# Mixture-of-experts loop: six cross-engine semaphores given a starting count of one, with the wait thresholds rebased

A Trainium2 kernel in raw Bass, reviewed for correctness before it was run.

## The reference

~~~python
import math
import jax, jax.numpy as jnp
from jax import lax
import numpy as np
D_MODEL = 1024
BATCH = 1
SEQ = 256
DEPTH = 1
DEC_BATCH = 8
DEC_SEQ = 1
PAST_LEN = 2048
PAGE_SIZE = 128
D_CONV = D_MODEL
CONV_W = 3
N_RET_HEADS = 4
RET_DK = D_MODEL // N_RET_HEADS
RET_DV = 2 * RET_DK
RET_QK = N_RET_HEADS * RET_DK
RET_VDIM = N_RET_HEADS * RET_DV
RET_CHUNK = 128
ROPE_BASE = 10000.0
N_EXPERTS = 32
TOP_K = 4
D_FF = D_MODEL
SWIGLU_ALPHA = 1.702
SWIGLU_LIMIT = 7.0
EXPERT_BLOCK = 128
NORM_EPS = 1e-5
SPLIT_WIDTHS = (D_CONV, D_CONV, D_CONV, RET_QK, RET_QK, RET_VDIM, RET_VDIM, D_MODEL, D_MODEL)
N_IN_COLS = sum(SPLIT_WIDTHS)
kernel_name = "hybrid_conv_retention_moe_step"
def rmsnorm(x, g):
    x32 = x.astype(jnp.float32)
    y = x32 * lax.rsqrt(jnp.mean(x32 * x32, axis=-1, keepdims=True) + NORM_EPS)
    return (y * g.astype(jnp.float32)).astype(x.dtype)
def rotary(x, pos):
    half = x.shape[-1] // 2
    inv = ROPE_BASE ** (-jnp.linspace(0.0, 1.0, half, dtype=jnp.float32))
    ang = pos.astype(jnp.float32)[:, None] * inv[None, :]
    cos = jnp.cos(ang)[None, :, None, :]
    sin = jnp.sin(ang)[None, :, None, :]
    x32 = x.astype(jnp.float32)
    x1, x2 = x32[..., :half], x32[..., half:]
    return jnp.concatenate([x1 * cos - x2 * sin, x1 * sin + x2 * cos], axis=-1)
def retention_chunkwise(q, k, v, s0):
    B, L, H, DK = q.shape
    DV = v.shape[-1]
    C = math.gcd(L, RET_CHUNK)
    n = L // C
    log_g = jnp.log1p(-jnp.exp2(-5.0 - jnp.arange(H, dtype=jnp.float32)))
    pos = jnp.arange(C, dtype=jnp.float32)
    diff = pos[:, None] - pos[None, :]
    decay_mask = jnp.where(diff >= 0, jnp.exp(jnp.maximum(diff, 0.0)[None] * log_g[:, None, None]), 0.0)
    q_decay = jnp.exp((pos + 1.0)[None, :] * log_g[:, None])[..., None]
    k_decay = jnp.exp((C - 1.0 - pos)[None, :] * log_g[:, None])[..., None]
    chunk_decay = jnp.exp(C * log_g)[:, None, None]
    def to_chunks(t):
        return t.reshape(B, n, C, H, t.shape[-1]).transpose(1, 0, 3, 2, 4)
    qc, kc, vc = to_chunks(q), to_chunks(k), to_chunks(v.astype(jnp.float32))
    def step(S, inp):
        qb, kb, vb = inp
        scores = jnp.einsum('bhqd,bhkd->bhqk', qb, kb) * decay_mask
        intra = jnp.einsum('bhqk,bhkv->bhqv', scores, vb)
        cross = jnp.einsum('bhqd,bhdv->bhqv', qb * q_decay, S)
        S_new = chunk_decay * S + jnp.einsum('bhkd,bhkv->bhdv', kb * k_decay, vb)
        return S_new, intra + cross
    s_final, out = lax.scan(step, s0.astype(jnp.float32), (qc, kc, vc))
    out = out.transpose(1, 0, 3, 2, 4).reshape(B, L, H, DV)
    return out, s_final.astype(s0.dtype)
def short_conv(u, buf, w):
    L = u.shape[1]
    full = jnp.concatenate([buf.astype(u.dtype), u], axis=1)
    y = w[0] * full[:, 0:L]
    for i in range(1, CONV_W):
        y = y + w[i] * full[:, i:i + L]
    return y, full[:, -(CONV_W - 1):]
def mixer(xn, pos, conv_buf, ret_state, w_in, conv_w, w_a, w_b, w_o):
    B, L, _ = xn.shape
    proj = jnp.einsum('bld,dc->blc', xn, w_in)
    idx = [int(i) for i in np.cumsum(SPLIT_WIDTHS)[:-1]]
    cb, cc, ch, q, k, v, g, ga, gb = jnp.split(proj, idx, axis=-1)
    conv_out, conv_new = short_conv(cc * ch, conv_buf, conv_w)
    o_a = jnp.einsum('blc,cd->bld', cb * conv_out, w_a)
    qh = rotary(q.reshape(B, L, N_RET_HEADS, RET_DK), pos)
    kh = rotary(k.reshape(B, L, N_RET_HEADS, RET_DK), pos) * (RET_DK ** -0.5)
    vh = v.reshape(B, L, N_RET_HEADS, RET_DV)
    r, ret_new = retention_chunkwise(qh, kh, vh, ret_state)
    r = r * lax.rsqrt(jnp.mean(r * r, axis=-1, keepdims=True) + NORM_EPS)
    r = (jax.nn.silu(g.astype(jnp.float32)) * r.reshape(B, L, RET_VDIM)).astype(xn.dtype)
    o_b = jnp.einsum('blv,vd->bld', r, w_b)
    merged = jax.nn.sigmoid(ga) * o_a + jax.nn.sigmoid(gb) * o_b
    return jnp.einsum('bld,de->ble', merged, w_o), conv_new, ret_new
def expert_ffn(xb, w1, b1, w2, b2):
    h = xb @ w1 + b1
    gate, up = h[:, :D_FF], h[:, D_FF:]
    gate = jnp.minimum(gate, SWIGLU_LIMIT)
    up = jnp.clip(up, -SWIGLU_LIMIT, SWIGLU_LIMIT)
    glu = gate * jax.nn.sigmoid(SWIGLU_ALPHA * gate)
    return ((up + 1.0) * glu) @ w2 + b2
def moe_ffn(x, w_router, b_router, w_e1, b_e1, w_e2, b_e2):
    shp = x.shape
    xt = x.reshape(-1, D_MODEL)
    T = xt.shape[0]
    logits = xt.astype(jnp.float32) @ w_router.astype(jnp.float32) + b_router.astype(jnp.float32)
    top_vals, top_idx = lax.top_k(logits, TOP_K)
    gates = jax.nn.softmax(top_vals, axis=-1)
    TK = T * TOP_K
    flat_e = top_idx.reshape(TK)
    order = jnp.argsort(flat_e, stable=True)
    sorted_e = flat_e[order]
    counts = jnp.zeros((N_EXPERTS,), jnp.int32).at[flat_e].add(1)
    padded = (counts + EXPERT_BLOCK - 1) // EXPERT_BLOCK * EXPERT_BLOCK
    pad_end = jnp.cumsum(padded)
    pad_start = pad_end - padded
    start = jnp.cumsum(counts) - counts
    dest = pad_start[sorted_e] + jnp.arange(TK, dtype=jnp.int32) - start[sorted_e]
    n_blocks = -(-TK // EXPERT_BLOCK) + N_EXPERTS
    rows = n_blocks * EXPERT_BLOCK
    token_of = (order // TOP_K).astype(jnp.int32)
    row_token = jnp.zeros((rows,), jnp.int32).at[dest].set(token_of)
    block_expert = jnp.minimum(
        jnp.searchsorted(pad_end, jnp.arange(n_blocks, dtype=jnp.int32) * EXPERT_BLOCK, side='right'),
        N_EXPERTS - 1).astype(jnp.int32)
    xb = xt[row_token].reshape(n_blocks, EXPERT_BLOCK, D_MODEL)
    def run_block(args):
        blk, e = args
        return expert_ffn(blk, w_e1[e], b_e1[e], w_e2[e], b_e2[e])
    yb = lax.map(run_block, (xb, block_expert)).reshape(rows, D_MODEL)
    y_assign = yb[dest] * gates.reshape(TK)[order][:, None].astype(x.dtype)
    y = jnp.zeros((T, D_MODEL), x.dtype).at[token_of].add(y_assign.astype(x.dtype))
    return y.reshape(shp)
def layer(x, pos, conv_buf, ret_state, norm1, w_in, conv_w, w_a, w_b, w_o,
          norm2, w_router, b_router, w_e1, b_e1, w_e2, b_e2):
    m, conv_new, ret_new = mixer(rmsnorm(x, norm1), pos, conv_buf, ret_state, w_in, conv_w, w_a, w_b, w_o)
    h = x + m
    h = h + moe_ffn(rmsnorm(h, norm2), w_router, b_router, w_e1, b_e1, w_e2, b_e2)
    return h, conv_new, ret_new
def setup_inputs(seed: int = 0) -> dict:
    key = jax.random.key(seed)
    ks = jax.random.split(key, 20)
    f32 = jnp.float32
    nrm = lambda k, s, sc: jax.random.normal(k, s, f32) * sc
    return {
        "x_prompt": nrm(ks[0], (BATCH, SEQ, D_MODEL), 1.0),
        "x_sample": nrm(ks[1], (DEC_BATCH, DEC_SEQ, D_MODEL), 1.0),
        "state_conv": nrm(ks[2], (DEPTH, DEC_BATCH, CONV_W - 1, D_CONV), 0.5),
        "state_ret": nrm(ks[3], (DEPTH, DEC_BATCH, N_RET_HEADS, RET_DK, RET_DV), 0.1),
        "norm1": 1.0 + nrm(ks[4], (DEPTH, D_MODEL), 0.02),
        "w_in": nrm(ks[5], (DEPTH, D_MODEL, N_IN_COLS), D_MODEL ** -0.5),
        "conv_w": nrm(ks[6], (DEPTH, CONV_W, D_CONV), CONV_W ** -0.5),
        "w_a": nrm(ks[7], (DEPTH, D_CONV, D_MODEL), D_CONV ** -0.5),
        "w_b": nrm(ks[8], (DEPTH, RET_VDIM, D_MODEL), RET_VDIM ** -0.5),
        "w_o": nrm(ks[9], (DEPTH, D_MODEL, D_MODEL), D_MODEL ** -0.5),
        "norm2": 1.0 + nrm(ks[10], (DEPTH, D_MODEL), 0.02),
        "w_router": nrm(ks[11], (DEPTH, D_MODEL, N_EXPERTS), D_MODEL ** -0.5),
        "b_router": nrm(ks[12], (DEPTH, N_EXPERTS), 0.01),
        "w_e1": nrm(ks[13], (DEPTH, N_EXPERTS, D_MODEL, 2 * D_FF), D_MODEL ** -0.5),
        "b_e1": nrm(ks[14], (DEPTH, N_EXPERTS, 2 * D_FF), 0.02),
        "w_e2": nrm(ks[15], (DEPTH, N_EXPERTS, D_FF, D_MODEL), D_FF ** -0.5),
        "b_e2": nrm(ks[16], (DEPTH, N_EXPERTS, D_MODEL), 0.02),
        "norm_f": 1.0 + nrm(ks[17], (D_MODEL,), 0.02),
    }
def reference(x_prompt, x_sample, state_conv, state_ret, norm1, w_in, conv_w, w_a, w_b, w_o,
              norm2, w_router, b_router, w_e1, b_e1, w_e2, b_e2, norm_f):
    B, L = x_prompt.shape[0], x_prompt.shape[1]
    pos_p = jnp.arange(L, dtype=jnp.int32)
    pos_s = PAST_LEN + jnp.arange(x_sample.shape[1], dtype=jnp.int32)
    h_p, h_s = x_prompt, x_sample
    conv_p_l, ret_p_l, conv_s_l, ret_s_l = [], [], [], []
    for l in range(DEPTH):
        conv0 = jnp.zeros((B, CONV_W - 1, D_CONV), x_prompt.dtype)
        ret0 = jnp.zeros((B, N_RET_HEADS, RET_DK, RET_DV), state_ret.dtype)
        h_p, cp, rp = layer(h_p, pos_p, conv0, ret0, norm1[l], w_in[l], conv_w[l], w_a[l], w_b[l], w_o[l],
                            norm2[l], w_router[l], b_router[l], w_e1[l], b_e1[l], w_e2[l], b_e2[l])
        h_s, cs, rs = layer(h_s, pos_s, state_conv[l], state_ret[l], norm1[l], w_in[l], conv_w[l], w_a[l],
                            w_b[l], w_o[l], norm2[l], w_router[l], b_router[l], w_e1[l], b_e1[l], w_e2[l], b_e2[l])
        conv_p_l.append(cp); ret_p_l.append(rp); conv_s_l.append(cs); ret_s_l.append(rs)
    y_prompt = rmsnorm(h_p, norm_f)
    y_sample = rmsnorm(h_s, norm_f)
    conv_prompt = jnp.stack(conv_p_l)
    ret_prompt = jnp.stack(ret_p_l)
    conv_sample = jnp.stack(conv_s_l)
    ret_sample = jnp.stack(ret_s_l)
    return (y_prompt, y_sample, conv_prompt, ret_prompt, conv_sample, ret_sample)
_drawn_inputs = setup_inputs
def setup_inputs(seed=0):
    import zlib
    import numpy as np
    out = dict(_drawn_inputs(seed))
    spreads = {}
    factors = {'b_router': 2.813, 'b_e1': 5.501, 'b_e2': 6.277, 'norm_f': 2.87}
    for name, (base, spread) in spreads.items():
        noise = np.random.default_rng([zlib.crc32(name.encode()), seed]).standard_normal(out[name].shape)
        drawn = base * np.exp(spread * noise) if base else spread * noise
        out[name] = __import__('jax').numpy.asarray(drawn.astype(out[name].dtype))
    for name, factor in factors.items():
        out[name] = (out[name] * factor).astype(out[name].dtype)
    return out
~~~

## The kernel before

This version passed the check below.

Parts that the change does not touch are left out, as marked.

~~~python
import concourse.bass as bass
from concourse import mybir
from contextlib import ExitStack
import numpy as np
F32 = mybir.dt.float32
I32 = mybir.dt.int32
ALU = mybir.AluOpType
ACT = mybir.ActivationFunctionType
AX = mybir.AxisListType
D = 1024
LP = 256
NS = 8
T = LP + NS
TT = 3
ROWS = (128, 128, NS)
KD = D // 128
H = 4
DK = D // H
DV = 2 * DK
NV = DV // 128
PAST = 2048
E = 32
TOP = 4
SLOTS = 64
PAIRS = E // 2
MAX_ROUNDS = -(-T // SLOTS)
ALPHA = 1.702
LIMIT = 7.0
EPS = 1e-5
NOT_ROUTED = 4096.0
RING = 12
CH = 2048
MIXER_CHUNKS = 5 * RING
PAIR_CHUNKS = 2 * RING
COUNTED = PAIR_CHUNKS - 4
C_COS, C_SIN, C_COSK, C_SINK = 0, T, 2 * T, 3 * T
C_MASK = 4 * T
C_ID = C_MASK + H * LP
C_TRI = C_ID + 128
C_KDEC = C_TRI + 128
C_SLOT = C_KDEC + 2 * H
C_THR = C_SLOT + SLOTS
N_CONST = C_THR + MAX_ROUNDS
W_CB, W_CC, W_CH, W_Q, W_K, W_V, W_G, W_GA, W_GB = (0, 1024, 2048, 3072, 4096, 5120, 7168, 9216, 10240)
R_STATE, R_CONV, R_NORM, N_PAR = 0, 2 * NS, 2 * NS + 3, 2 * NS + 4
def gamma(h):
    return 1.0 - 2.0 ** (-5 - h)
def shape_constants():
    f = np.float32
    c = np.zeros((128, N_CONST), f)
    pos = np.concatenate([np.arange(LP), np.full(NS, PAST)]).astype(f)
    inv = f(10000.0) ** (-np.linspace(0.0, 1.0, 128, dtype=f))
    ang = (pos[None, :] * inv[:, None]).astype(f)
    c[:, C_COS:C_COS + T] = np.cos(ang)
    c[:, C_SIN:C_SIN + T] = np.sin(ang)
    c[:, C_COSK:C_COSK + T] = c[:, C_COS:C_COS + T] * f(DK ** -0.5)
    c[:, C_SINK:C_SINK + T] = c[:, C_SIN:C_SIN + T] * f(DK ** -0.5)
    p = np.arange(128)
    q = np.arange(LP)
    for h in range(H):
        d = q[None, :] - p[:, None]
        c[:, C_MASK + h * LP:C_MASK + (h + 1) * LP] = np.where(d >= 0, gamma(h) ** np.maximum(d, 0), 0.0)
# ... lines 63 to 123 left out
def build(nc, a, o):
    plan, uses = bank_plan()
    ctx = ExitStack()
    with ctx:
        def sb(name, shape, dt=F32):
            return ctx.enter_context(nc.sbuf_tensor(name, shape, dt))
        def sem(name):
            return ctx.enter_context(nc.semaphore(name))
# ... lines 132 to 172 left out
        S = [view(17480 + 1024 * n, 2, DV) for n in range(3)]
        vb = [view(20552 + 512 * n, DV) for n in range(2)]
        cc = view(8704, 4, T)
        U = view(9760, 4, T + 2)
# ... lines 177 to 184 left out
        P = view(6208, TT * 2, SLOTS)
# ... lines 186 to 200 left out
        psum = [ctx.enter_context(nc.psum_tensor(f"bank{n}", [128, 512], F32)) for n in range(8)]
# ... lines 202 to 208 left out
        v_dram = nc.dram_tensor("v_decode", (H, NS, DV), F32, kind="Internal").ap()
# ... lines 210 to 232 left out
        selected, routed, rounds_ready, gT_ready = sem("selected"), sem("routed"), sem("rounds_ready"), sem("gT_ready")
        cols_ready, pick_ready, P_ready = sem("cols_ready"), sem("pick_ready"), sem("P_ready")
        gathered, xg_lo, xg_hi = sem("gathered"), sem("xg_lo"), sem("xg_hi")
        pg_turned, pgT_ready = sem("pg_turned"), sem("pgT_ready")
        up_done, g_clip, u_clip, sig_ready, ug_ready, act_ready = (sem("up_done"), sem("g_clip"), sem("u_clip"),
                                                                   sem("sig_ready"), sem("ug_ready"), sem("act_ready"))
        act_turned, actT_ready, down_done, y_ready = sem("act_turned"), sem("actT_ready"), sem("down_done"), sem("y_ready")
        combined, added, round_done = sem("combined"), sem("added"), sem("round_done")
        sumsq3, mean3, root3, y_scaled, y_out = sem("sumsq3"), sem("mean3"), sem("root3"), sem("y_scaled"), sem("y_out")
        block = ctx.enter_context(nc.Block())
# ... lines 243 to 267 left out
            for g in range(2):
                for n, w in (("cc", W_CC), ("ch", W_CH), ("cb", W_CB)):
                    yield from group(w_in, w + 512 * g, ((n, g), 3))
            for n, w, c in (("ga", w_in, W_GA), ("wa", a["w_a"][0], 0), ("gb", w_in, W_GB)):
                for g in range(2):
                    yield from group(w, c + 512 * g, ((n, g), 3))
            for g in range(2):
                for half in range(2):
                    yield from group(a["w_b"][0][D * half:D * (half + 1), :], 512 * g, (("wb", g), 3))
            for g in range(2):
                yield from group(a["w_o"][0], 512 * g, ("wo", 2, g))
        w1_rows = a["w_e1"].rearrange("l e (k p) n -> (l e) k p n", p=128)
        w2_rows = a["w_e2"].rearrange("l e (k two p) n -> (l e) k p two n", p=128, two=2)
        @block.sync
        def _(sp):
            sp.dma_start(hx[:, 0:2, :], a["x_prompt"][0].rearrange("(t p) d -> p t d", p=128)).then_inc(x_in, 16)
            sp.dma_start(hx[0:NS, 2, :], a["x_sample"][:, 0, :]).then_inc(x_in, 16)
            sp.dma_start(cst[:, :], a["tables"]).then_inc(cst_in, 16)
            mixer = list(mixer_chunks())
            assert len(mixer) == MIXER_CHUNKS
            def slot_free(n):
                bank, use = plan[mixer[n][1]]
                sp.wait_ge(filled[bank], use)
            for n, (src, _) in enumerate(mixer):
                if n >= RING:
                    slot_free(n - RING)
                sp.dma_start(ring[:, n % RING, :].rearrange("p (k n) -> p k n", k=4), src).then_inc(chunk[n % RING], 16)
            def pair_order():
                return [(True, e, k) for e in range(2) for k in range(8)] + [(False, e, k) for e in range(2) for k in range(4)]
            def used(it, n):
                w1, e, k = pair_order()[n]
                if k == (7 if w1 else 3):
                    sp.wait_ge(up_done if w1 else down_done, 2 * it + (e + 1))
                else:
                    before = 7 * e + k if w1 else 14 + 3 * e + k
                    sp.wait_ge(chunk_used, COUNTED * it + (before + 1))
            def load_pair(it, pair, first=False):
                for n, (w1, e, k) in enumerate(pair_order()):
                    dst = ring[:, n % RING, :]
                    if w1:
                        src = w1_rows[bass.ds(2 * pair + e, 1), k].rearrange("e p n -> p (e n)")
                    else:
                        src = w2_rows[bass.ds(2 * pair + e, 1), k].rearrange("e p two n -> p (e two) n")
                        dst = dst.rearrange("p (two n) -> p two n", two=2)
                    if n >= RING:
                        used(it, n - RING)
                    elif first:
                        slot_free(MIXER_CHUNKS - RING + n)
                    else:
                        used(it - 1, n + RING)
                    sp.dma_start(dst, src).then_inc(chunk[n % RING], 16)
            load_pair(0, 0, first=True)
            with sp.Fori(1, PAIRS) as pair:
                load_pair(pair, pair)
            sp.wait_ge(rounds_ready, 1)
            rounds = sp.value_load(rounds_i[0:1, 0:1], min_val=1, max_val=MAX_ROUNDS)
            with sp.If(rounds > 1):
                with sp.Fori(1, rounds) as r:
                    with sp.Fori(0, PAIRS) as pair:
                        load_pair(r * PAIRS + pair, pair)
            for t in range(TT):
                sp.wait_ge(y_scaled, t + 1)
                dst = o["y_prompt"][0, 128 * t:128 * (t + 1), :] if t < 2 else o["y_sample"][:, 0, :]
                sp.dma_start(dst, hx[0:ROWS[t], t, :]).then_inc(y_out, 16)
            sp.wait_ge(y_out, 16 * TT)
        @block.gpsimd
        def _(pool):
# ... lines 335 to 342 left out
            def load(n):
                h, b = divmod(n, NS)
                if n >= 3:
                    pool.wait_ge(S_out[n % 3], 16 * (n // 3))
                    was_h, was_b = divmod(n - 3, NS)
                    if was_b == NS - 1:
                        pool.wait_ge(filled[5], plan[("rs", was_h)][1])
                    else:
                        pool.wait_ge(S_read, (NS - 1) * was_h + was_b + 1)
                pool.dma_start(S[n % 3], src[b, h].rearrange("(k p) v -> p k v", p=128)).then_inc(S_in[n % 3], 16)
# ... lines 353 to 358 left out
                pool.dma_start(vb[n % 2], v_dram[h, b:b + 1, :].to_broadcast([128, DV])).then_inc(vb_in[n % 2], 16)
            for n in range(3):
                load(n)
            for n in range(2):
                load_v(n)
            for n in range(total):
                h, b = divmod(n, NS)
                pool.wait_ge(S_new, n + 1)
                pool.dma_start(o["ret_sample"][0, b, h].rearrange("(k p) v -> p k v", p=128), S[n % 3])\
                    .then_inc(S_out[n % 3], 16)
                if n + 2 < total:
                    load_v(n + 2)
                if n + 3 < total:
                    load(n + 3)
            for n in range(3):
                pool.wait_ge(S_out[n], 16 * len(range(n, total, 3)))
            pool.wait_ge(rT_ready, H)
            pool.wait_ge(filled[5], plan[("ss", H - 1)][1])
            pool.wait_ge(ctok_out, 32)
            pool.memset(b1[:, :], 0.0).then_inc(b1_zero, 1)
            pool.wait_ge(b1_zero, 1)
            pool.dma_start(b1[0:E, :], a["b_e1"][0]).then_inc(late_in, 16)
            pool.dma_start(b2[0:E, :], a["b_e2"][0]).then_inc(late_in, 16)
            pool.dma_start(n2b[:, :], a["norm2"][0:1, :].to_broadcast([128, D])).then_inc(late_in, 16)
            pool.dma_start(nfb[:, :], a["norm_f"].rearrange("(o n) -> o n", o=1).to_broadcast([128, D])).then_inc(late_in, 16)
            pool.wait_ge(routed, 1)
            pool.wait_ge(rounds_ready, 1)
            rounds = pool.value_load(rounds_i[0:1, 0:1], min_val=1, max_val=MAX_ROUNDS)
            with pool.Fori(0, rounds) as r:
                with pool.Fori(0, PAIRS) as pair:
                    it = r * PAIRS + pair
                    e = 2 * pair
                    pool.wait_ge(P_ready, 2 * it)
                    pool.tensor_copy(rgc[:, :, :, :], rg[:, :, :, bass.ds(e, 2)]).then_inc(cols_ready, 1)
                    pool.wait_ge(up_done, 2 * it)
                    pool.tensor_copy(pick[:, :, :],
                                     cst[:, bass.ds(e + C_ID, 2)].rearrange("p (e o) -> p e o", o=1)
                                     .to_broadcast([128, 2, SLOTS])).then_inc(pick_ready, 1)
                pool.wait_ge(cols_ready, PAIRS * (r + 1))
                pool.tensor_tensor(rg[:, 0, :, :], rg[:, 0, :, :],
                                   cst[:, C_THR + 1:C_THR + 2].rearrange("p (a o) -> p a o", a=1).to_broadcast([128, TT, E]),
                                   ALU.subtract).then_inc(round_done, 1)
                pool.wait_ge(round_done, r + 1)
        @block.scalar
        def _(ac):
            ac.dma_start(prow[R_STATE:R_STATE + 2 * NS, :], a["state_conv"][0].rearrange("b w d -> (b w) d")).then_inc(prow_in, 16)
            ac.dma_start(prow[R_CONV:R_CONV + 3, :], a["conv_w"][0]).then_inc(prow_in, 16)
            ac.dma_start(prow[R_NORM:R_NORM + 1, :], a["norm1"]).then_inc(prow_in, 16)
            ac.dma_start(router[:, :, :], a["w_router"][0].rearrange("(k p) e -> p k e", p=128)).then_inc(prow_in, 16)
            ac.dma_start(router_b[:, :], a["b_router"].to_broadcast([128, E])).then_inc(prow_in, 16)
            ac.dma_start(o["conv_sample"][0, :, 0, :], a["state_conv"][0, :, 1, :]).then_inc(row0_out, 16)
            ac.wait_ge(x_in, 32)
            ac.wait_ge(const_set, 6)
            for t, n in enumerate(ROWS):
                ac.activation(squares_out[0:n, t, :], hx[0:n, t, :], ACT.Square, accum_out=stat[0:n, t:t + 1]).then_inc(sumsq, 1)
            ac.wait_ge(mean1, 1)
            ac.activation(stat[:, 6:9], stat[:, 3:6], ACT.Sqrt).then_inc(root1, 1)
            ac.wait_ge(emptied[4], plan["par"][1])
            for k in range(1, KD, 2):
                name = (f"xT{k // 4}", k % 4)
                ins = ac.activation(xnT[:, k, :], read(ac, name)[:, 0:T], ACT.Copy, scale=par[:, k, R_NORM:R_NORM + 1])
                empties(ins, name)
            def norm_head(h):
                ac.wait_ge(emptied[4], plan[("rsT", h)][1])
                for g in range(2):
                    ac.wait_ge(emptied[6 + g], plan[("out", h, g)][1])
                if h >= 1:
                    ac.wait_ge(filled[5], plan[("ss", h - 1)][1])
                ac.activation(sq[:, :, :], rT[:, NV * h:NV * (h + 1), :], ACT.Square).then_inc(sq_ready, 1)
                bank = read(ac, ("ss", h))
                if h >= 1:
                    ac.wait_ge(rT_ready, h)
                ins = ac.activation(rinv[:, :], bank[:, 0:T], ACT.Sqrt, scale=1.0 / DV, bias=stat[:, 15:16])
                empties(ins, ("ss", h))
            def decode_scale(h):
                for b in range(NS):
                    n = NS * h + b
                    ac.wait_ge(S_in[n % 3], 16 * (n // 3 + 1))
# ... lines 437 to 501 left out
            ac.wait_ge(emptied[4], plan["ct0"][1])
            ac.wait_ge(emptied[5], plan["ct1"][1])
            ac.dma_start(o["conv_prompt"][0, 0], ctok[0:2, :]).then_inc(ctok_out, 16)
            ac.dma_start(o["conv_sample"][0, :, 1, :], ctok[2:2 + NS, :]).then_inc(ctok_out, 16)
            for name, dst in (("ga", merged), ("gb", gbs)):
                for g in range(2):
                    for j in range(4):
                        use = ((name, g), j)
                        bank = read(ac, use)
                        if name == "ga" and g == 0 and j == 0:
                            ac.wait_ge(rT_ready, H)
                        if name == "gb" and g == 0 and j == 0:
                            ac.wait_ge(filled[3], plan[(("wa", 1), 3)][1])
                        ins = ac.activation(dst[:, 4 * g + j, :], bank[:, 0:T], ACT.Sigmoid)
                        empties(ins, use)
            for t, n in enumerate(ROWS):
                for c in range(2):
                    ac.wait_ge(emptied[2 * t + c], plan[("wo", t, c)][1])
                ac.activation(squares_out[0:n, t, :], hx[0:n, t, :], ACT.Square,
                              accum_out=stat[0:n, t:t + 1]).then_inc(sumsq2, 1)
            ac.wait_ge(mean2, 1)
            ac.activation(stat[:, 6:9], stat[:, 3:6], ACT.Sqrt).then_inc(root2, 1)
            for t, n in enumerate(ROWS):
                ac.wait_ge(neg_max, t + 1)
                ac.activation(small[0:n, 8 + t, :], small[0:n, t, :], ACT.Exp, bias=stat[0:n, 9 + t:10 + t]).then_inc(gate_exp, 1)
            ac.wait_ge(rounds_ready, 1)
            rounds = ac.value_load(rounds_i[0:1, 0:1], min_val=1, max_val=MAX_ROUNDS)
            with ac.Fori(0, rounds) as r:
                with ac.Fori(0, PAIRS) as pair:
                    it = r * PAIRS + pair
                    ac.wait_ge(gathered, 2 * it + 1)
                    ac.activation(xgT[:, 0:4, :], psum[6][:, :].rearrange("p (k s) -> p k s", k=4), ACT.Copy).then_inc(xg_lo, 1)
                    ac.wait_ge(pg_turned, it + 1)
                    ac.activation(pgT[:, :], psum[5][:, 0:T], ACT.Copy).then_inc(pgT_ready, 1)
                    for e in range(2):
                        ac.wait_ge(g_clip, 2 * it + e + 1)
                        ac.activation(sig[:, e, :], gcl[:, e, :], ACT.Sigmoid, scale=ALPHA).then_inc(sig_ready, 1)
                    for e in range(2):
                        ac.wait_ge(act_turned, 2 * it + e + 1)
                        ac.activation(actT[:, e, :], psum[5][:, :], ACT.Copy).then_inc(actT_ready, 1)
            for t, n in enumerate(ROWS):
                if t == 0:
                    ac.wait_ge(added, 6 * PAIRS * rounds)
                ac.activation(squares_out[0:n, t, :], hx[0:n, t, :], ACT.Square,
                              accum_out=stat[0:n, t:t + 1]).then_inc(sumsq3, 1)
            ac.wait_ge(mean3, 1)
            ac.activation(stat[:, 6:9], stat[:, 3:6], ACT.Sqrt).then_inc(root3, 1)
            ac.wait_ge(row0_out, 16)
            ac.wait_ge(st_out, 16 * H)
        @block.vector
        def _(v):
            steps = [0]
            def own(ins):
                steps[0] += 1
                ins.then_inc(dve, 1)
            def settle():
                v.wait_ge(dve, steps[0])
            def mean_to(src, dst, out_sem):
                v.tensor_scalar(dst, src, 1.0 / D, EPS, ALU.mult, ALU.add).then_inc(out_sem, 1)
            empties(v.tensor_copy(par[:, :, :], read(v, "par")[:, 0:KD * N_PAR].rearrange("p (k n) -> p k n", k=KD)), "par")
            v.wait_ge(const_set, 6)
            own(v.memset(stat[:, 15:16], EPS))
            v.wait_ge(sumsq, 3)
            mean_to(stat[:, 0:3], stat[:, 3:6], mean1)
            v.wait_ge(root1, 1)
            own(v.reciprocal(stat[:, 9:12], stat[:, 6:9]))
            settle()
            for t, n in enumerate(ROWS):
                v.tensor_scalar(xn[0:n, t, :], hx[0:n, t, :], stat[0:n, 9 + t:10 + t], None, ALU.mult).then_inc(xn_ready, 1)
            v.wait_ge(emptied[4], plan["par"][1])
            for k in range(0, KD, 2):
                name = (f"xT{k // 4}", k % 4)
                ins = v.tensor_scalar(xnT[:, k, :], read(v, name)[:, 0:T], par[:, k, R_NORM:R_NORM + 1], None, ALU.mult)
                empties(ins, name)
            for j in range(4):
                v.wait_ge(emptied[j], plan[("xT1", j)][1])
            v.tensor_copy(xsT[:, :, 0:NS], xnT[:, :, LP:T]).then_inc(xsT_ready, 1)
            def rotate(name, dst, cs, sn):
                for n in range(2):
                    a0, a1 = ((name, 2 * n), (name, 2 * n + 1))
                    x1, x2 = read(v, a0)[:, 0:T], read(v, a1)[:, 0:T]
                    own(v.tensor_tensor(rot[:, 0, :], x1, cs, ALU.mult))
                    own(v.tensor_tensor(rot[:, 1, :], x2, sn, ALU.mult))
                    ins = v.tensor_tensor(rot[:, 2, :], x1, sn, ALU.mult)
                    empties(ins, a0)
# ... lines 587 to 729 left out
            for t, n in enumerate(ROWS):
                ins = v.tensor_tensor(small[0:n, t, :], bank[0:n, E * t:E * (t + 1)], router_b[0:n, :], ALU.add)
                if t == 2:
                    empties(ins, "logits")
                else:
                    own(ins)
            v.wait_ge(emptied[4], plan["logits"][1])
# ... lines 737 to 778 left out
                own(v.tensor_tensor(ex, ex, rg[0:n, 1, t, :], ALU.mult))
                settle()
                own(v.reduce_sum(small[0:n, 7, 4:5], ex, AX.X))
                settle()
                own(v.reciprocal(small[0:n, 7, 5:6], small[0:n, 7, 4:5]))
                settle()
                ins = v.tensor_scalar(rg[0:n, 1, t, :], ex, small[0:n, 7, 5:6], None, ALU.mult)
                if t < 2:
                    own(ins)
            settle()
            ins.then_inc(routed, 1)
            v.wait_ge(routed, 1)
            ins = v.tensor_copy(gT[0:E, :], read(v, "gT")[0:E, 0:T])
            ins.then_inc(gT_ready, 1)
            for t, n in enumerate(ROWS):
                for c in range(2):
                    name = ("b2", t, c)
                    bank = read(v, name)
                    ins = v.tensor_tensor(hx[0:n, t, 512 * c:512 * (c + 1)], hx[0:n, t, 512 * c:512 * (c + 1)],
                                          bank[0:n, :], ALU.add)
                    empties(ins, name)
            for b in range(4):
                v.wait_ge(emptied[b], uses[b])
            v.wait_ge(rounds_ready, 1)
            rounds = v.value_load(rounds_i[0:1, 0:1], min_val=1, max_val=MAX_ROUNDS)
            slots = slot_no.rearrange("p (o s) -> p o s", o=1).to_broadcast([128, 2 * TT, SLOTS])
            def per_slot(n):
                return rgc[:, n, :, :].rearrange("p t (e o) -> p (t e) o", o=1).to_broadcast([128, 2 * TT, SLOTS])
            with v.Fori(0, rounds) as r:
                with v.Fori(0, PAIRS) as pair:
                    it = r * PAIRS + pair
                    v.wait_ge(cols_ready, it + 1)
                    v.wait_ge(pg_turned, it)
                    v.tensor_tensor(P, slots, per_slot(0), ALU.is_equal).then_inc(P_ready, 1)
                    v.wait_ge(P_ready, 2 * it + 1)
                    v.tensor_tensor(Pg, P, per_slot(1), ALU.mult).then_inc(P_ready, 1)
                    v.wait_ge(gathered, 2 * it + 2)
                    v.tensor_copy(xgT[:, 4:8, :], psum[7][:, :].rearrange("p (k s) -> p k s", k=4)).then_inc(xg_hi, 1)
                    for e in range(2):
                        v.wait_ge(up_done, 2 * it + e + 1)
                        v.tensor_scalar(gcl[:, e, :], psum[2 * e][:, :], LIMIT, None, ALU.min).then_inc(g_clip, 1)
                        v.tensor_scalar(ucl[:, e, :], psum[2 * e + 1][:, :], LIMIT, -LIMIT, ALU.min, ALU.max).then_inc(u_clip, 1)
                        v.wait_ge(g_clip, 2 * it + e + 1)
                        v.wait_ge(u_clip, 2 * it + e + 1)
                        v.scalar_tensor_tensor(ucl[:, e, :], ucl[:, e, :], 1.0, gcl[:, e, :], ALU.add, ALU.mult)\
                            .then_inc(ug_ready, 1)
                        v.wait_ge(ug_ready, 2 * it + e + 1)
                        v.wait_ge(sig_ready, 2 * it + e + 1)
                        v.tensor_tensor(acts[:, e, :], ucl[:, e, :], sig[:, e, :], ALU.mult).then_inc(act_ready, 1)
                    for e in range(2):
                        v.wait_ge(down_done, 2 * it + e + 1)
                        v.tensor_copy(ysb[SLOTS * e:SLOTS * (e + 1), 0:512], psum[4][0:64, :]).then_inc(y_ready, 1)
                        v.tensor_copy(ysb[SLOTS * e:SLOTS * (e + 1), 512:1024], psum[4][64:128, :]).then_inc(y_ready, 1)
                    for t, n in enumerate(ROWS):
                        for c in range(2):
                            v.wait_ge(combined, 6 * it + 2 * t + c + 1)
                            v.tensor_tensor(hx[0:n, t, 512 * c:512 * (c + 1)], hx[0:n, t, 512 * c:512 * (c + 1)],
                                            psum[6 + c][0:n, :], ALU.add).then_inc(added, 1)
                    v.wait_ge(added, 6 * (it + 1))
            v.wait_ge(sumsq3, 3)
            mean_to(stat[:, 0:3], stat[:, 3:6], mean3)
            v.wait_ge(root3, 1)
            own(v.reciprocal(stat[:, 9:12], stat[:, 6:9]))
            settle()
            for t, n in enumerate(ROWS):
                v.scalar_tensor_tensor(hx[0:n, t, :], hx[0:n, t, :], stat[0:n, 9 + t:10 + t], nfb[0:n, :],
                                       ALU.mult, ALU.mult).then_inc(y_scaled, 1)
        @block.tensor
        def _(pe):
            at = [0]
            def chunk_ready(n):
                pe.wait_ge(chunk[n % RING], 16 * (n // RING + 1))
            def weight(n, k):
                return ring[:, n % RING, 512 * k:512 * (k + 1)]
            def project(name, rhs, groups=1):
                first = at[0]
                at[0] += 2 * groups
                for j in range(4):
                    bank = fill(pe, (name, j))
                    for k in range(KD * groups):
                        n = first + k // 4
                        if j == 0 and k % 4 == 0:
                            chunk_ready(n)
                        ins = pe.matmul(bank[:, 0:T], weight(n, k % 4)[:, 128 * j:128 * (j + 1)], rhs[:, k, :],
                                        start=k == 0, stop=k == KD * groups - 1)
                    fills(ins, (name, j))
            pe.wait_ge(cst_in, 16)
            pe.wait_ge(prow_in, 80)
            bank = fill(pe, "par")
            for k in range(KD):
                ins = pe.transpose(bank[:, N_PAR * k:N_PAR * (k + 1)], prow[0:N_PAR, 128 * k:128 * (k + 1)],
                                   ident[0:N_PAR, 0:N_PAR])
            fills(ins, "par")
            pe.wait_ge(xn_ready, 3)
            for k in range(KD):
                name = (f"xT{k // 4}", k % 4)
                bank = fill(pe, name)
                for t, n in enumerate(ROWS):
                    ins = pe.transpose(bank[:, 128 * t:128 * t + n], xn[0:n, t, 128 * k:128 * (k + 1)], ident[0:n, 0:n])
                fills(ins, name)
            for j in range(4):
                pe.wait_ge(emptied[j], plan[("xT1", j)][1])
            def decode(h):
# ... lines 882 to 902 left out
            for h in range(H):
# ... lines 904 to 910 left out
                for t in range(3):
                    bank = fill(pe, (("v", h), t))
                    for k in range(KD):
# ... lines 914 to 916 left out
                        if t < 2:
                            ins = pe.matmul(bank[:, :], xnT[:, k, 128 * t:128 * (t + 1)], w, start=k == 0, stop=k == KD - 1)
                        else:
                            for j in range(4):
                                ins = pe.matmul(bank[32 * j:32 * (j + 1), 0:128], xsT[:, k, :], w[:, 128 * j:128 * (j + 1)],
# ... lines 922 to 1020 left out
            for t, n in enumerate(ROWS):
                for s in range(t + 1):
                    ins = pe.matmul(bank[0:n, E * t:E * (t + 1)], (tri if s == t else ones)[0:ROWS[s], 0:n],
                                    rg[0:ROWS[s], 1, s, :], start=s == 0, stop=s == t)
            fills(ins, "rank")
            bank = fill(pe, "count")
            for s in range(TT):
                ins = pe.matmul(bank[:, 0:E], ones[0:ROWS[s], :], rg[0:ROWS[s], 1, s, :], start=s == 0, stop=s == TT - 1)
            fills(ins, "count")
            pe.wait_ge(routed, 1)
            bank = fill(pe, "gT")
            for t, n in enumerate(ROWS):
                ins = pe.transpose(bank[0:E, 128 * t:128 * t + n], rg[0:n, 1, t, :], ident[0:n, 0:n])
            fills(ins, "gT")
            pe.wait_ge(gT_ready, 1)
            pe.wait_ge(late_in, 64)
            for t, n in enumerate(ROWS):
                for c in range(2):
                    bank = fill(pe, ("b2", t, c))
                    fills(pe.matmul(bank[0:n, :], gT[0:E, 128 * t:128 * t + n], b2[0:E, 512 * c:512 * (c + 1)],
                                    start=True, stop=True), ("b2", t, c))
            for b in range(4):
                pe.wait_ge(emptied[b], uses[b])
            rounds_at = rounds_i[0:1, 0:1]
            pe.wait_ge(rounds_ready, 1)
            rounds = pe.value_load(rounds_at, min_val=1, max_val=MAX_ROUNDS)
            uses_before = MIXER_CHUNKS // RING
            with pe.Fori(0, rounds) as r:
                with pe.Fori(0, PAIRS) as pair:
                    it = r * PAIRS + pair
                    def slot_ready(n):
                        pe.wait_ge(chunk[n % RING], 32 * it + 16 * (uses_before + n // RING + 1))
                    pe.wait_ge(P_ready, 2 * it + 2)
                    pe.wait_ge(added, 6 * it)
                    for half in range(2):
                        for k in range(4 * half, 4 * half + 4):
                            for t, n in enumerate(ROWS):
                                ins = pe.matmul(psum[6 + half][:, 128 * (k % 4):128 * (k % 4 + 1)],
                                                xn2[0:n, t, 128 * k:128 * (k + 1)],
                                                P[0:n, 2 * t:2 * t + 2, :],
                                                start=t == 0, stop=t == TT - 1)
                        ins.then_inc(gathered, 1)
                    pe.wait_ge(actT_ready, 2 * it)
                    for t, n in enumerate(ROWS):
                        ins = pe.transpose(psum[5][:, 128 * t:128 * t + n],
                                           Pg[0:n, 2 * t:2 * t + 2, :].rearrange("p e s -> p (e s)"), ident[0:n, 0:n])
                    ins.then_inc(pg_turned, 1)
                    pe.wait_ge(pick_ready, it + 1)
                    for e in range(2):
                        if e == 0:
                            pe.wait_ge(xg_lo, it + 1)
                            pe.wait_ge(xg_hi, it + 1)
                        for k in range(-1, KD):
                            if k >= 0:
                                slot_ready(KD * e + k)
                            for q in range(2):
                                for half in range(2):
                                    out = psum[2 * e + q][64 * half:64 * (half + 1), :]
                                    c = D * q + 512 * half
                                    if k < 0:
                                        pe.matmul(out, pick[:, e, :], b1[:, c:c + 512], start=True, stop=False)
                                    else:
                                        ins = pe.matmul(out, xgT[:, k, 64 * e:64 * (e + 1)],
                                                        ring[:, (KD * e + k) % RING, c:c + 512], start=False, stop=k == KD - 1)
                            if k >= 0:
                                ins.then_inc(up_done if k == KD - 1 else chunk_used, 1)
                    for e in range(2):
                        pe.wait_ge(act_ready, 2 * it + e + 1)
                        if e == 0:
                            pe.wait_ge(pgT_ready, it + 1)
                        else:
                            pe.wait_ge(actT_ready, 2 * it + e)
                        for k in range(4):
                            ins = pe.transpose(psum[5][:, 128 * k:128 * (k + 1)], acts[:, e, 128 * k:128 * (k + 1)], ident)
                        ins.then_inc(act_turned, 1)
                        pe.wait_ge(actT_ready, 2 * it + e + 1)
                        pe.wait_ge(y_ready, 4 * it + 2 * e)
                        for f in range(KD):
                            n = 2 * KD + 4 * e + f // 2
                            if f % 2 == 0:
                                slot_ready(n)
                            lhs = actT[:, e, 128 * (f % 4) + 64 * (f // 4):128 * (f % 4) + 64 * (f // 4) + 64]
                            for half in range(2):
                                c = D * (f % 2) + 512 * half
                                ins = pe.matmul(psum[4][64 * half:64 * (half + 1), :], lhs, ring[:, n % RING, c:c + 512],
                                                start=f == 0, stop=f == KD - 1)
                            if f % 2 == 1:
                                ins.then_inc(down_done if f == KD - 1 else chunk_used, 1)
                    pe.wait_ge(y_ready, 4 * it + 4)
                    for t, n in enumerate(ROWS):
                        for c in range(2):
                            if t:
                                pe.wait_ge(added, 6 * it + 2 * t + c - 1)
                            pe.matmul(psum[6 + c][0:n, :], pgT[:, 128 * t:128 * t + n], ysb[:, 512 * c:512 * (c + 1)],
                                      start=True, stop=True).then_inc(combined, 1)
INPUTS = ["x_prompt", "x_sample", "state_conv", "state_ret", "norm1", "w_in", "conv_w", "w_a", "w_b", "w_o", "norm2",
          "w_router", "b_router", "w_e1", "b_e1", "w_e2", "b_e2", "norm_f"]
OUTPUTS = [("y_prompt", (1, LP, D)), ("y_sample", (NS, 1, D)), ("conv_prompt", (1, 1, 2, D)),
           ("ret_prompt", (1, 1, H, DK, DV)), ("conv_sample", (1, NS, 2, D)), ("ret_sample", (1, NS, H, DK, DV))]
def kernel(**inputs):
    import concourse.bacc as bacc
    from concourse.bass_utils import run_bass_kernel_spmd
    nc = bacc.Bacc("TRN2", target_bir_lowering=False, num_devices=1)
    arrays = {name: np.ascontiguousarray(inputs[name]) for name in INPUTS}
    arrays["tables"] = shape_constants()
    a = {n: nc.dram_tensor(f"in_{n}", x.shape, F32, kind="ExternalInput").ap() for n, x in arrays.items()}
    o = {n: nc.dram_tensor(f"out_{n}", s, F32, kind="ExternalOutput").ap() for n, s in OUTPUTS}
    build(nc, a, o)
    r = run_bass_kernel_spmd(nc, [{f"in_{n}": x for n, x in arrays.items()}], core_ids=[0])
    return tuple(r.results[0][f"out_{n}"] for n, _ in OUTPUTS)
~~~

## The change

The expert loop's back-pressure waits had a threshold of zero on the first trip. Six of its semaphores, `P_ready`, `added`, `y_ready`, `actT_ready`, `pg_turned` and `up_done`, now start at `PRIMED = 1`, raised by the engine that later produces on them. Every wait on those semaphores moves up by the same constant, so the first trip waits for a real count and later trips keep the old handshake.

~~~diff
--- before.py
+++ after.py
@@ -26,8 +26,9 @@
 MAX_ROUNDS = -(-T // SLOTS)
 ALPHA = 1.702
 LIMIT = 7.0
 EPS = 1e-5
+PRIMED = 1
 NOT_ROUTED = 4096.0
 RING = 12
 CH = 2048
 MIXER_CHUNKS = 5 * RING
@@ -296,9 +297,9 @@
                 return [(True, e, k) for e in range(2) for k in range(8)] + [(False, e, k) for e in range(2) for k in range(4)]
             def used(it, n):
                 w1, e, k = pair_order()[n]
                 if k == (7 if w1 else 3):
-                    sp.wait_ge(up_done if w1 else down_done, 2 * it + (e + 1))
+                    sp.wait_ge(up_done if w1 else down_done, 2 * it + (e + 1 + (PRIMED if w1 else 0)))
                 else:
                     before = 7 * e + k if w1 else 14 + 3 * e + k
                     sp.wait_ge(chunk_used, COUNTED * it + (before + 1))
             def load_pair(it, pair, first=False):
@@ -387,11 +388,11 @@
             with pool.Fori(0, rounds) as r:
                 with pool.Fori(0, PAIRS) as pair:
                     it = r * PAIRS + pair
                     e = 2 * pair
-                    pool.wait_ge(P_ready, 2 * it)
+                    pool.wait_ge(P_ready, 2 * it + PRIMED)
                     pool.tensor_copy(rgc[:, :, :, :], rg[:, :, :, bass.ds(e, 2)]).then_inc(cols_ready, 1)
-                    pool.wait_ge(up_done, 2 * it)
+                    pool.wait_ge(up_done, 2 * it + PRIMED)
                     pool.tensor_copy(pick[:, :, :],
                                      cst[:, bass.ds(e + C_ID, 2)].rearrange("p (e o) -> p e o", o=1)
                                      .to_broadcast([128, 2, SLOTS])).then_inc(pick_ready, 1)
                 pool.wait_ge(cols_ready, PAIRS * (r + 1))
@@ -400,8 +401,9 @@
                                    ALU.subtract).then_inc(round_done, 1)
                 pool.wait_ge(round_done, r + 1)
         @block.scalar
         def _(ac):
+            ac.sem_inc(actT_ready, PRIMED)
             ac.dma_start(prow[R_STATE:R_STATE + 2 * NS, :], a["state_conv"][0].rearrange("b w d -> (b w) d")).then_inc(prow_in, 16)
             ac.dma_start(prow[R_CONV:R_CONV + 3, :], a["conv_w"][0]).then_inc(prow_in, 16)
             ac.dma_start(prow[R_NORM:R_NORM + 1, :], a["norm1"]).then_inc(prow_in, 16)
             ac.dma_start(router[:, :, :], a["w_router"][0].rearrange("(k p) e -> p k e", p=128)).then_inc(prow_in, 16)
@@ -530,9 +532,9 @@
                 with ac.Fori(0, PAIRS) as pair:
                     it = r * PAIRS + pair
                     ac.wait_ge(gathered, 2 * it + 1)
                     ac.activation(xgT[:, 0:4, :], psum[6][:, :].rearrange("p (k s) -> p k s", k=4), ACT.Copy).then_inc(xg_lo, 1)
-                    ac.wait_ge(pg_turned, it + 1)
+                    ac.wait_ge(pg_turned, it + (1 + PRIMED))
                     ac.activation(pgT[:, :], psum[5][:, 0:T], ACT.Copy).then_inc(pgT_ready, 1)
                     for e in range(2):
                         ac.wait_ge(g_clip, 2 * it + e + 1)
                         ac.activation(sig[:, e, :], gcl[:, e, :], ACT.Sigmoid, scale=ALPHA).then_inc(sig_ready, 1)
@@ -540,9 +542,9 @@
                         ac.wait_ge(act_turned, 2 * it + e + 1)
                         ac.activation(actT[:, e, :], psum[5][:, :], ACT.Copy).then_inc(actT_ready, 1)
             for t, n in enumerate(ROWS):
                 if t == 0:
-                    ac.wait_ge(added, 6 * PAIRS * rounds)
+                    ac.wait_ge(added, 6 * PAIRS * rounds + PRIMED)
                 ac.activation(squares_out[0:n, t, :], hx[0:n, t, :], ACT.Square,
                               accum_out=stat[0:n, t:t + 1]).then_inc(sumsq3, 1)
             ac.wait_ge(mean3, 1)
             ac.activation(stat[:, 6:9], stat[:, 3:6], ACT.Sqrt).then_inc(root3, 1)
@@ -550,8 +552,10 @@
             ac.wait_ge(st_out, 16 * H)
         @block.vector
         def _(v):
             steps = [0]
+            for primed in (P_ready, added, y_ready):
+                v.sem_inc(primed, PRIMED)
             def own(ins):
                 steps[0] += 1
                 ins.then_inc(dve, 1)
             def settle():
@@ -807,16 +811,16 @@
             with v.Fori(0, rounds) as r:
                 with v.Fori(0, PAIRS) as pair:
                     it = r * PAIRS + pair
                     v.wait_ge(cols_ready, it + 1)
-                    v.wait_ge(pg_turned, it)
+                    v.wait_ge(pg_turned, it + PRIMED)
                     v.tensor_tensor(P, slots, per_slot(0), ALU.is_equal).then_inc(P_ready, 1)
-                    v.wait_ge(P_ready, 2 * it + 1)
+                    v.wait_ge(P_ready, 2 * it + (1 + PRIMED))
                     v.tensor_tensor(Pg, P, per_slot(1), ALU.mult).then_inc(P_ready, 1)
                     v.wait_ge(gathered, 2 * it + 2)
                     v.tensor_copy(xgT[:, 4:8, :], psum[7][:, :].rearrange("p (k s) -> p k s", k=4)).then_inc(xg_hi, 1)
                     for e in range(2):
-                        v.wait_ge(up_done, 2 * it + e + 1)
+                        v.wait_ge(up_done, 2 * it + (e + 1 + PRIMED))
                         v.tensor_scalar(gcl[:, e, :], psum[2 * e][:, :], LIMIT, None, ALU.min).then_inc(g_clip, 1)
                         v.tensor_scalar(ucl[:, e, :], psum[2 * e + 1][:, :], LIMIT, -LIMIT, ALU.min, ALU.max).then_inc(u_clip, 1)
                         v.wait_ge(g_clip, 2 * it + e + 1)
                         v.wait_ge(u_clip, 2 * it + e + 1)
@@ -833,9 +837,9 @@
                         for c in range(2):
                             v.wait_ge(combined, 6 * it + 2 * t + c + 1)
                             v.tensor_tensor(hx[0:n, t, 512 * c:512 * (c + 1)], hx[0:n, t, 512 * c:512 * (c + 1)],
                                             psum[6 + c][0:n, :], ALU.add).then_inc(added, 1)
-                    v.wait_ge(added, 6 * (it + 1))
+                    v.wait_ge(added, 6 * it + (6 + PRIMED))
             v.wait_ge(sumsq3, 3)
             mean_to(stat[:, 0:3], stat[:, 3:6], mean3)
             v.wait_ge(root3, 1)
             own(v.reciprocal(stat[:, 9:12], stat[:, 6:9]))
@@ -845,8 +849,10 @@
                                        ALU.mult, ALU.mult).then_inc(y_scaled, 1)
         @block.tensor
         def _(pe):
             at = [0]
+            for primed in (pg_turned, up_done):
+                pe.sem_inc(primed, PRIMED)
             def chunk_ready(n):
                 pe.wait_ge(chunk[n % RING], 16 * (n // RING + 1))
             def weight(n, k):
                 return ring[:, n % RING, 512 * k:512 * (k + 1)]
@@ -1049,19 +1055,19 @@
                 with pe.Fori(0, PAIRS) as pair:
                     it = r * PAIRS + pair
                     def slot_ready(n):
                         pe.wait_ge(chunk[n % RING], 32 * it + 16 * (uses_before + n // RING + 1))
-                    pe.wait_ge(P_ready, 2 * it + 2)
-                    pe.wait_ge(added, 6 * it)
+                    pe.wait_ge(P_ready, 2 * it + (2 + PRIMED))
+                    pe.wait_ge(added, 6 * it + PRIMED)
                     for half in range(2):
                         for k in range(4 * half, 4 * half + 4):
                             for t, n in enumerate(ROWS):
                                 ins = pe.matmul(psum[6 + half][:, 128 * (k % 4):128 * (k % 4 + 1)],
                                                 xn2[0:n, t, 128 * k:128 * (k + 1)],
                                                 P[0:n, 2 * t:2 * t + 2, :],
                                                 start=t == 0, stop=t == TT - 1)
                         ins.then_inc(gathered, 1)
-                    pe.wait_ge(actT_ready, 2 * it)
+                    pe.wait_ge(actT_ready, 2 * it + PRIMED)
                     for t, n in enumerate(ROWS):
                         ins = pe.transpose(psum[5][:, 128 * t:128 * t + n],
                                            Pg[0:n, 2 * t:2 * t + 2, :].rearrange("p e s -> p (e s)"), ident[0:n, 0:n])
                     ins.then_inc(pg_turned, 1)
@@ -1088,14 +1094,14 @@
                         pe.wait_ge(act_ready, 2 * it + e + 1)
                         if e == 0:
                             pe.wait_ge(pgT_ready, it + 1)
                         else:
-                            pe.wait_ge(actT_ready, 2 * it + e)
+                            pe.wait_ge(actT_ready, 2 * it + (e + PRIMED))
                         for k in range(4):
                             ins = pe.transpose(psum[5][:, 128 * k:128 * (k + 1)], acts[:, e, 128 * k:128 * (k + 1)], ident)
                         ins.then_inc(act_turned, 1)
-                        pe.wait_ge(actT_ready, 2 * it + e + 1)
-                        pe.wait_ge(y_ready, 4 * it + 2 * e)
+                        pe.wait_ge(actT_ready, 2 * it + (e + 1 + PRIMED))
+                        pe.wait_ge(y_ready, 4 * it + (2 * e + PRIMED))
                         for f in range(KD):
                             n = 2 * KD + 4 * e + f // 2
                             if f % 2 == 0:
                                 slot_ready(n)
@@ -1105,13 +1111,13 @@
                                 ins = pe.matmul(psum[4][64 * half:64 * (half + 1), :], lhs, ring[:, n % RING, c:c + 512],
                                                 start=f == 0, stop=f == KD - 1)
                             if f % 2 == 1:
                                 ins.then_inc(down_done if f == KD - 1 else chunk_used, 1)
-                    pe.wait_ge(y_ready, 4 * it + 4)
+                    pe.wait_ge(y_ready, 4 * it + (4 + PRIMED))
                     for t, n in enumerate(ROWS):
                         for c in range(2):
                             if t:
-                                pe.wait_ge(added, 6 * it + 2 * t + c - 1)
+                                pe.wait_ge(added, 6 * it + (2 * t + c - 1 + PRIMED))
                             pe.matmul(psum[6 + c][0:n, :], pgT[:, 128 * t:128 * t + n], ysb[:, 512 * c:512 * (c + 1)],
                                       start=True, stop=True).then_inc(combined, 1)
 INPUTS = ["x_prompt", "x_sample", "state_conv", "state_ret", "norm1", "w_in", "conv_w", "w_a", "w_b", "w_o", "norm2",
           "w_router", "b_router", "w_e1", "b_e1", "w_e2", "b_e2", "norm_f"]
~~~

## The check

The check is the build for the chip, then a run in the instruction-level simulator with its race detector on. The run must end, and the outputs must be finite and agree with the reference within bounds. The ways it can end:

A. it passes
B. a data race: two accesses to the same memory (SBUF, PSUM or DRAM) that nothing orders, a PSUM bank conflict among them
C. a semaphore race: a wait that different increments can meet, or an increment or clear that is not ordered with a wait and can change what the wait sees
D. deadlock or hang: instructions wait on each other for ever, whether the build finds the cycle, the simulator stops, or the run times out
E. NaN or inf turns up in an output or on the way
F. wrong values: finite, but they differ from the reference by more than the check allows
G. a read of memory that was never written or still holds another tile's data, or an access out of bounds
H. the build refuses the kernel: no space, an operand or instruction that the hardware rules do not allow, or a check of the builder such as low-precision accumulation
I. the chip stops the program with an error

## The review, before the run

The change touches no operand, shape, layout or arithmetic. The questions are whether every wait on the six semaphores moved by exactly one, whether the starting increments can race or block, and whether the builder accepts them. A wait left unshifted would pass one producer step early. A wait shifted on an unprimed semaphore could hang.

**Who raises each semaphore.** The prime is best raised by the later producer, or two engines would increment one semaphore and something would have to order them.
- `P_ready`, `added` and `y_ready` are primed by `v.sem_inc(primed, PRIMED)`. Their `.then_inc` calls are all on vector instructions.
- `actT_ready` is primed by `ac.sem_inc`, and its only producer is the scalar copy into `actT`.
- `pg_turned` and `up_done` are primed on the tensor queue, where the transposes and matmuls raise them.

Each semaphore keeps a single incrementing engine, and the prime is first in that queue. None of the six is a DMA semaphore, so the multiples of 16 are undisturbed.

The Trainium skill's PSUM page warns that a sequencer increment does not show that earlier engine work completed. A prime stands for no work, so nothing rests on it.

**`up_done`: 1, then 2 and 3 in trip 0.**
- Sync's `used` waits for 2 and 3, with `PRIMED if w1 else 0` leaving `down_done` alone.
- Vector waits for 2 and 3.
- Pool's `2 * it + PRIMED` is 1 in trip 0 and 3 in trip 1, after both experts have read `pick`.

**`P_ready`: 1, then 2 (P) and 3 (Pg).**
- Vector waits for 2 before Pg, and the tensor engine waits for 3.
- Pool waits for 1, then 3 before overwriting `rgc`.

**`pg_turned`: 1, then 2.**
- Scalar waits for `it + (1 + PRIMED)` = 2 before reading bank 5.
- Vector waits for 1, then 2 in trip 1 before overwriting P and Pg.

**`actT_ready`: 1, then 2 and 3.**
- The Pg transpose into bank 5 waits for 1, then 3 in trip 1.
- The e=1 transposes wait for 2, which is the e=0 evacuation of bank 5.
- The down matmuls wait for 2 and 3.

**`y_ready`: 1, then 3 and 5.**
- Bank 4 is refilled after 1 (e=0) and 3 (e=1).
- The combine waits for 5, and trip 1 starts at 5.

**`added`: 1, then 2 to 7.**
- The combine at t=1, c=0 waits for 2, the bank 6 add of t=0. At c=1 it waits for 3, the bank 7 add.
- At t=2 the thresholds are 4 and 5, the t=1 adds.
- The gather of trip 1 waits for 7, and vector's trip end waits for `6 * it + 7`.
- Scalar's final `6 * PAIRS * rounds + PRIMED` is 97 for one round and 481 for five, equal to the final count.

**Later rounds.** `it = r * PAIRS + pair` keeps counting and the primes run once outside the loops, so the offset stays one. Sync's first pair passes a Python integer, giving a plain threshold of 2.

**Deadlock.** The primes precede every wait in their queues, so trip 0's thresholds of 1 are always reached. Each later wait depends on the same producer step as before.

**Unprimed semaphores.** `chunk_used`, `down_done`, `gathered`, `combined`, `act_turned`, `cols_ready`, `pick_ready`, `g_clip` and the rest have unchanged waits, correctly.

**Buffers and numerics.** `rgc`, `pick`, `P`, `Pg`, `xgT`, `actT`, `ysb` and banks 4 to 7 keep their ordering edges. No new read occurs and no value changes.

**Build.** The thresholds remain affine in `it` or `rounds`. The tensor queue's thresholds in `2 * it` go from offsets 0 to 2 to offsets 1 to 3, so register demand there barely moves.

**Least trust.** The place that deserves the least trust is `sem_inc` itself: whether the builder accepts it on the vector, scalar and tensor queues, and how the race detector models it beside completion increments. A wait on one of the six hidden in the omitted lines would also matter, but all six belong to the expert loop, which is fully visible apart from unrelated setup.

Chances: A 0.88, B 0.02, C 0.04, D 0.02, E 0.003, F 0.007, G 0.005, H 0.02, I 0.005.

Forecast: A

## The result

The version passed the check.

## Which parts matter

Each of these was run through the same check:

- the change without its part at lines 391 to 534 (from `pool.wait_ge(P_ready, 2 * it)`) of the kernel before: failed with a data race ("RaceCondition: Single-core race (core 0) / WRITE(rgc) without proper synchronization with prior op READ(rgc) which is DVE instruction #369, but this WRITE is only synchronized with DVE instructions through #368. / Prior Instruction I-2122 : DVE TensorTensor wait:S[P_ready]>=R[DVE_tmp_2119] out=[dt.float32@arena_set+6592:[[21700, 128], [1, 384]]] in=[dt.float32@arena_set+6208:[[21700, 128], [1, 384]], dt.float32@rgc_set+6:[[12, 128], [1, 6], [0, 64]]] op=AluOpType.mult  update:S[P_ready]++1")
- the change without its part at lines 1053 to 1092 (from `pe.wait_ge(P_ready, 2 * it + 2)`) of the kernel before: failed with a data race ("RaceCondition: Single-core race (core 0) / READ(arena) without proper synchronization with prior op WRITE(arena) which is DVE instruction #369, but this READ is only synchronized with DVE instructions through #368. / Prior Instruction I-2125 : DVE TensorTensor wait:S[P_ready]>=R[DVE_tmp_2122] out=[dt.float32@arena_set+6592:[[21700, 128], [1, 384]]] in=[dt.float32@arena_set+6208:[[21700, 128], [1, 384]], dt.float32@rgc_set+6:[[12, 128], [1, 6], [0, 64]]] op=AluOpType.mult  update:S[P_ready]++1")
- the change without its part at lines 1096 to 1113 (from `pe.wait_ge(actT_ready, 2 * it + e + 1)`) of the kernel before: failed with a data race ("RaceCondition: Single-core race (core 0) / WRITE(arena) without proper synchronization with prior op READ(arena) which is PE instruction #1575, but this WRITE is only synchronized with PE instructions through #1573. / Prior Instruction I-4164 :  PE Matmult out=[dt.float32@bank4_set+32768:[[512, 64], [1, 512]]] in=[dt.float32@ring_set+8704:[[24576, 128], [1, 512]], dt.float32@arena_set+11464:[[21700, 128], [1, 64]]] start_tensor_calc=True stop_tensor_calc=False tile_size=(128, 64) tile_position=(0, 64) ")

## Why

The version holds because each prime adds one to a semaphore and every visible wait on that semaphore also rose by one. Each wait is therefore met by the same producer step as before or, where the old threshold was zero, by the prime. Three runs with part of the change left out show that the match matters. Each part covers several lines, so each run decides only the wait that its message points to.

**`P_ready`, pool side.** Vector primes it to 1, P raises it to 2 and Pg to 3. `pool.wait_ge(P_ready, 2 * it + PRIMED)` is 3 in trip 1, so `rgc` is overwritten only after Pg has read it. With the part at lines 391 to 534 left out, the threshold in trip 1 is 2, which P alone meets. The run failed with a WRITE(rgc) against the READ(rgc) of a DVE TensorTensor. Its `mult` operator and its operands are those of Pg, and the write was ordered only through the DVE instruction before it.

That part also holds the prime `ac.sem_inc(actT_ready, PRIMED)`, pool's `up_done` wait and scalar's `pg_turned` wait. By the code, losing the prime alone would also hang trip 0. In code order the tensor engine meets `pe.wait_ge(actT_ready, 2 * it + PRIMED)` before the transposes that raise `act_turned`. Scalar's copy, the only other source of `actT_ready`, waits for `act_turned`. The race was what the run reported; this hang was not run on its own.

**`P_ready`, tensor side.** `pe.wait_ge(P_ready, 2 * it + (2 + PRIMED))` is 3 in trip 0, which Pg meets. With the part at lines 1053 to 1092 left out it is 2, which P meets. The tensor engine can then reach the Pg transposes before Pg is written. The run reported a READ(arena) against that same `mult` write.

**`actT_ready`, down projection.** `pe.wait_ge(actT_ready, 2 * it + (e + 1 + PRIMED))` is 2 for e=0 in trip 0, which scalar's copy meets. With the part at lines 1096 to 1113 left out it is 1, which the prime already meets. The run reported a WRITE(arena) against a READ(arena) by a matmul into `bank4`. That matmul's 64-wide arena operand fits `actT`, whose only visible writer is scalar's copy. The ordering through #1573 and the read at #1575 fit the code: the fourth transpose raises `act_turned`, and the two `f == 0` matmuls follow it. The message does not name the writer.

**Places with no separate run.** These rest on counting.
- `y_ready` goes 1, 3, 5, against waits of 1, 3 and 5.
- `added` goes from 1 to 7. The combine waits for 2 to 5, the next gather for 7, and scalar's final wait for `6 * PAIRS * rounds + PRIMED`.
- `up_done` reaches 2 and 3, which are sync's thresholds for the last w1 chunk of each expert. Unshifted, sync could refill a ring slot that is still being read (not run).
- Scalar's `pg_turned` wait is 2 in trip 0. Unshifted, the prime would let it read bank 5 before the Pg transposes (not run on its own; the run without lines 391 to 534 reported the `rgc` race).

**The primes.** Each is issued once, outside the loops, by the engine that makes the later increments. The pass shows that the build accepts `sem_inc` on these queues and that the race detector finds no fault with it.

The evidence does not test the vector-side waits, sync's wait or any of the six primes one by one.

## On a chip

The PSUM page of the Trainium skill says that a sequencer increment is not a completion signal; by the code this does no harm here, since a prime stands for no work. Nothing shown covers a chip run of these primes, nor how the semaphores are brought to zero before them.

## The review in hindsight

The forecast was right. The deciding step was to state the failure mode first, "A wait left unshifted would pass one producer step early", and then to work out each semaphore's values against each wait. The three runs with parts left out failed in just that way, on `P_ready` twice and on what fits `actT_ready` once.

Checking that each prime sits on the producing engine also closed the semaphore race. Naming `sem_inc` as the least trusted place was fair, because no other line shown uses it; the pass settled it for the build and the simulator. The counts given for `added`, `y_ready` and `up_done` agree with the code. No real flaw stands out.

## What to carry to other kernels

When a semaphore is given a starting count, list every wait on it across all engines and move each by that count. In the runs here, restoring unshifted thresholds let an engine run ahead of the step it should wait for, and the result was a data race. For each wait, name the instruction whose increment meets it in the first trip and in the second. Raise the starting count from the engine that makes the later increments, and check that no wait was moved on a semaphore that was not primed.
